# A change to a kernel

A Trainium2 kernel in Tile. Each change is traced through the code before it is run; then its result is given, and at the end why.

## The inputs

From the reference program:

~~~python
D_MODEL = 1024
BATCH = 1
SEQ = 2048
DEPTH = 1
DEC_BATCH = 1
DEC_SEQ = 2048
PAST_LEN = 128
HEAD_DIM = 64
A_HEADS = 8
A_KV_HEADS = 2
A_GROUP = A_HEADS // A_KV_HEADS
B_HEADS = 8
A_WIDTH = A_HEADS * HEAD_DIM
A_KV_WIDTH = A_KV_HEADS * HEAD_DIM
B_WIDTH = B_HEADS * HEAD_DIM
MIX_WIDTH = A_WIDTH + B_WIDTH
WINDOW = 128
A_BLOCK = 128
ROT_DIM = HEAD_DIM // 4
ROPE_THETA = 500000.0
GRID_W = 64
NA_ROWS_MAX = 8
NA_COLS = 16
NA_COL_BLOCK = 16
NA_KEY_COLS = 32
NA_N_COL_BLOCKS = GRID_W // NA_COL_BLOCK
PLE_DIM = 256
EPS = 1e-6
IN_WIDTHS = (A_WIDTH, A_KV_WIDTH, A_KV_WIDTH, A_WIDTH, B_WIDTH, B_WIDTH, B_WIDTH, B_WIDTH)
IN_WIDTH = sum(IN_WIDTHS)
IN_SPLITS = [int(v) for v in np.cumsum(IN_WIDTHS)[:-1]]
kernel_name = 'hymba_style_window_gqa_neighbourhood_encoder'
_drawn_inputs = setup_inputs
def setup_inputs(seed: int = 0) -> dict:
    key = jax.random.key(seed)
    ks = jax.random.split(key, 16)
    f32 = jnp.float32
    nrm = jax.random.normal
    return {
        'x_prompt': nrm(ks[0], (BATCH, SEQ, D_MODEL), f32),
        'x_sample': nrm(ks[1], (DEC_BATCH, DEC_SEQ, D_MODEL), f32),
        'p_prompt': nrm(ks[2], (DEPTH, BATCH, SEQ, PLE_DIM), f32),
        'p_sample': nrm(ks[3], (DEPTH, DEC_BATCH, DEC_SEQ, PLE_DIM), f32),
        'norm_w': 1.0 + 0.02 * nrm(ks[4], (DEPTH, D_MODEL), f32),
        'w_in': nrm(ks[5], (DEPTH, D_MODEL, IN_WIDTH), f32) * D_MODEL ** -0.5,
        'q_norm_a': 1.0 + 0.02 * nrm(ks[6], (DEPTH, HEAD_DIM), f32),
        'k_norm_a': 1.0 + 0.02 * nrm(ks[7], (DEPTH, HEAD_DIM), f32),
        'sink_a': 0.5 * nrm(ks[8], (DEPTH, A_HEADS), f32),
        'q_norm_b': 1.0 + 0.02 * nrm(ks[9], (DEPTH, HEAD_DIM), f32),
        'k_norm_b': 1.0 + 0.02 * nrm(ks[10], (DEPTH, HEAD_DIM), f32),
        'rpb_b': 0.1 * nrm(ks[11], (DEPTH, B_HEADS, 2 * NA_ROWS_MAX - 1, 2 * NA_COLS - 1), f32),
        'w_out': nrm(ks[12], (DEPTH, MIX_WIDTH, D_MODEL), f32) * MIX_WIDTH ** -0.5,
        'w_ple': nrm(ks[13], (DEPTH, PLE_DIM, D_MODEL), f32) * PLE_DIM ** -0.5,
        'w_ple_gate': nrm(ks[14], (DEPTH, D_MODEL, D_MODEL), f32) * D_MODEL ** -0.5,
    }
def setup_inputs(seed=0):
    import zlib
    import numpy as np
    out = dict(_drawn_inputs(seed))
    spreads = {}
    factors = {'norm_w': 8.0,
     'q_norm_a': 8.0,
     'k_norm_a': 8.0,
     'sink_a': 8.0,
     'q_norm_b': 8.0,
     'k_norm_b': 8.0,
     'rpb_b': 8.0,
     'p_prompt': 3.543,
     'p_sample': 3.551,
     'w_ple': 3.537,
     'w_ple_gate': 5.069}
    for name, (base, spread) in spreads.items():
        noise = np.random.default_rng([zlib.crc32(name.encode()), seed]).standard_normal(out[name].shape)
        drawn = base * np.exp(spread * noise) if base else spread * noise
        out[name] = jnp.asarray(drawn.astype(out[name].dtype))
    for name, factor in factors.items():
        out[name] = (out[name] * factor).astype(out[name].dtype)
    return out
~~~

## The kernel

This version passes the check below. Parts that the changes do not touch are left out, as marked.

~~~python
# ... lines 1 to 5 stand in the diff
from concourse import mybir
from concourse.masks import make_identity
F32 = mybir.dt.float32
F32R = mybir.dt.float32r
I32 = mybir.dt.int32
AF = mybir.ActivationFunctionType
ALU = mybir.AluOpType
AX = mybir.AxisListType
SEQ = 2048
DM = 1024
NT = SEQ // 128
KT = DM // 128
HD = 64
# ... lines 19 to 32 left out
def bias_offsets():
    off, pos = {}, 0
    for b in (0, 1, 3):
        for cb in (0, 1, 3):
            _, nr, _, nc_, _ = window(b, cb)
            off[(row_type(b), col_type(cb))] = (pos, nr * nc_)
            pos += 4 * nr * nc_
    return off, pos
BIAS_OFF, BIAS_COLS = bias_offsets()
PSB = {"pj": 3, "sc": 3, "ms": 2}
PSM = {"pt": "sc"}
SB = 5
KA = 12
# ... lines 46 to 51 stand in the diff
    (0.00, 1, "sc", 0), (0.06, 1, "sc", 1), (0.10, 0, "po", 0), (0.14, 1, "sc", 2), (0.18, 0, "po", 1),
    (0.24, 1, "sc", 3), (0.28, 0, "po", 2), (0.30, 0, "fin", 0), (0.50, 1, "prep", 0),
    (0.75, 1, "pt", 0), (0.83, 1, "pt", 1), (0.90, 1, "pt", 2),
)
PLAN_B = (
    (0.00, 1, "sc", 0), (0.03, 1, "sc", 1), (0.07, 1, "sc", 2), (0.09, 0, "po", 2), (0.11, 1, "sc", 3), (0.16, 0, "po", 3),
    (0.24, 0, "fin", 0), (0.35, 1, "prep", 0),
    (0.45, 1, "pt", 0), (0.52, 1, "pt", 1), (0.60, 1, "pt", 2), (0.66, 1, "po", 0), (0.74, 1, "pt", 3), (0.80, 1, "po", 1),
)
def emit(ctx, tc, io):
    nc = tc.nc
    dram = ctx.enter_context(tc.tile_pool(name="dram", bufs=1, space=bass.MemoryType.DRAM))
    cp = ctx.enter_context(tc.tile_pool(name="const", bufs=1))
    pp = ctx.enter_context(tc.tile_pool(name="psum", bufs=2, space=bass.MemoryType.PSUM))
    def ptile(shape, tag, name):
        tag = PSM.get(tag, tag)
        return pp.tile(shape, F32, tag=tag, name=name, bufs=PSB[tag])
    ident = cp.tile([128, 128], F32, tag="ident", name="ident")
    make_identity(nc, ident)
    nw = cp.tile([128, KT], F32, tag="nw", name="nw")
    nc.sync.dma_start(nw, io["norm_w"])
# ... lines 73 to 77 left out
    wk = cp.tile([128, 2], F32, tag="wk", name="wk")
    wkt = cp.tile([128, 4], F32, tag="wkt", name="wkt")
    nc.sync.dma_start(wkt, io["qk_norms"])
    nc.vector.tensor_tensor(out=wk[:, 0:1], in0=wkt[:, 0:1], in1=wkt[:, 1:2], op=ALU.mult)
    nc.vector.tensor_tensor(out=wk[:, 1:2], in0=wkt[:, 2:3], in1=wkt[:, 3:4], op=ALU.mult)
    nc.vector.tensor_scalar_mul(wk, wk, 0.125)
    nc.vector.memset(wk[0:16, 0:1], 0.125)
    nc.vector.memset(wk[64:80, 0:1], 0.125)
    main = ctx.enter_context(tc.tile_pool(name="main", bufs=1))
    oa_d = [dram.tile([512, SEQ], F32, tag=f"oa_d{s}", name=f"oa_d{s}") for s in range(2)]
    ob_d = [dram.tile([4, 128, 4, 4, 128], F32, tag=f"ob_d{s}", name=f"ob_d{s}") for s in range(2)]
    ms_d = dram.tile([2 * SEQ], F32, tag="ms_d", name="ms_d")
    def rsqrt(pool, v, y, n, tag):
# ... lines 91 to 94 left out
        nc.vector.tensor_scalar(out=y.bitcast(I32), in0=i2, scalar1=-1, scalar2=0x5F3759DF,
                                op0=ALU.mult, op1=ALU.add)
        for _ in range(3):
            nc.vector.scalar_tensor_tensor(out=a, in0=y, scalar=-0.5, in1=y, op0=ALU.mult, op1=ALU.mult)
            nc.vector.tensor_tensor(out=a, in0=a, in1=v, op=ALU.mult)
            nc.vector.scalar_tensor_tensor(out=y, in0=a, scalar=1.5, in1=y, op0=ALU.add, op1=ALU.mult)
    copies = []
    def copied(src, rows, width):
        n = src.shape[1]
        d = dram.tile([rows, n], F32, tag=src.tensor.name + "_c", name=src.tensor.name + "_c")
        copies.extend((d[128 * j:128 * j + 128, c:c + width], src[128 * j:128 * j + 128, c:c + width])
                      for c in range(0, n, width) for j in range(rows // 128))
        return d
    def split_w(w, raw, sc):
        if sc is not None:
            nc.scalar.activation(w[:, 0], raw, AF.Copy, scale=sc)
            nc.vector.scalar_tensor_tensor(out=w[:, 1], in0=raw, scalar=sc, in1=w[:, 0].bitcast(F32),
                                           op0=ALU.mult, op1=ALU.subtract)
        else:
            nc.scalar.copy(w[:, 0], raw)
            nc.vector.tensor_tensor(out=w[:, 1], in0=raw, in1=w[:, 0].bitcast(F32), op=ALU.subtract)
    def load_w(pool, tag, src, c0, nk, scaled):
        ws = []
        for j in range(nk):
            w = pool.tile([128, 2, 512], F32R, tag=f"{tag}{j}", name=f"{tag}{j}", bufs=1)
            raw = w[:, 1].bitcast(F32)
            nc.sync.dma_start(raw, src[128 * j:128 * j + 128, c0:c0 + 512])
            split_w(w, raw, nw[:, j:j + 1] if scaled else None)
            ws.append(w)
        return ws
    def load_first(j0, w, src):
        n = w[0].shape[-1]
        st = main.tile([128, 2, 512], F32, tag="p_t", name="ws", bufs=3)
        nc.sync.dma_start(st[:, :, :n], src.rearrange("(j p) c -> p j c", p=128))
        for i in range(2):
            split_w(w[i], st[:, i, :n], nw[:, j0 + i:j0 + i + 1])
    last_pe = []
    def pinned(ins):
        if last_pe:
            tc.add_manual_dep(ins.ins, last_pe.pop().name,
                              mybir.DependencyInfo(mybir.DependencyClass.NoSync, mybir.DependencyReason.DATA),
                              reason="tensor engine order")
        last_pe.append(ins.ins)
    def mm(out, lhsT, rhs, start, stop):
        pinned(nc.tensor.matmul(out, lhsT, rhs, start=start, stop=stop))
    def tr(out, in_):
        pinned(nc.tensor.transpose(out, in_, ident))
    def project(ps, xr, w, cost):
        for k in range(KT):
            for i, (a, b) in enumerate(((0, 0), (0, 1), (1, 0))):
                mm(ps, xr[:, a, k, :], w(k, b), k == 0 and i == 0, k == KT - 1 and i == 2)
                yield cost
    def softmax(i, ps, n, bias, sm):
        s = main.tile([128, 512], F32, tag="s", name="s", bufs=SB)
        nc.vector.tensor_tensor_reduce(out=s[:, :n], in0=ps[:, :n], in1=bias, scale=1.0, scalar=-3.0e38,
                                       op0=ALU.add, op1=ALU.max, accum_out=sm["mx"][:, i:i + 1])
        sm["s"].append(s)
    def sm_tiles():
        return {"s": [], **{k: ap.tile([128, 4], F32, tag=k, name=k, bufs=3) for k in ("mx", "nm", "den", "rd")}}
    def exps(sm, n, fct, gs, sink=None):
# ... lines 155 to 157 left out
        else:
            nc.vector.scalar_tensor_tensor(out=nm, in0=mx, scalar=-1.0, in1=sink[1], op0=ALU.mult, op1=ALU.min)
# ... lines 160 to 162 left out
        if sink is not None:
            es = ap.tile([128, 4], F32, tag="es", name="es", bufs=3)
            nc.vector.tensor_tensor(out=es, in0=sink[0], in1=nm, op=ALU.add)
            nc.scalar.activation(es, es, AF.Exp)
            nc.vector.tensor_tensor(out=den, in0=den, in1=es, op=ALU.add)
# ... lines 168 to 170 left out
        nc.gpsimd.tensor_tensor(out=g2, in0=gs.rearrange("p (h d) -> p h d", h=4),
                                in1=rd.unsqueeze(2).broadcast_to([128, 4, HD]), op=ALU.mult)
        return g2.rearrange("p h d -> p (h d)")
    def split_q(pqt, q1, q2):
        for e in range(2):
            a, z = 64 * e, 64 - 64 * e
            nc.scalar.copy(q1[e][a:a + 64], pqt[a:a + 64])
            nc.vector.tensor_tensor(out=q2[e][a:a + 64], in0=pqt[a:a + 64], in1=q1[e][a:a + 64].bitcast(F32),
                                    op=ALU.subtract)
            nc.scalar.copy(q1[e][z:z + 64], pqt[a:a + 64])
# ... lines 181 to 190 left out
    def load_next():
        key = next(loads, None)
        if key is not None:
            kind, f, i = key
            staged[key] = main.tile([128, 512], F32, tag="stage", name="st" + kind, bufs=2)
            if kind == "n":
                s, t = divmod(f, NT)
                src = io["x_n"][s][128 * t:128 * t + 128]
            else:
                src = io["x_a"][f] if f < 2 * NT else io["x_b"][f % (2 * NT)]
            nc.sync.dma_start(staged[key], src[:, 512 * i:512 * i + 512])
    xt, stats = {}, {}
    def split(f, i):
        if f >= 6 * NT:
            return
        if i == 0:
            xt[f] = main.tile([128, 2, KT, 128], F32R, tag="xr", name="xr", bufs=2)
        raw = staged.pop(("x", f, i)).rearrange("p (k t) -> p k t", k=4)
        hi, lo = (xt[f][:, a, 4 * i:4 * i + 4] for a in range(2))
        nc.scalar.copy(hi, raw)
        nc.gpsimd.tensor_tensor(out=lo, in0=raw, in1=hi.bitcast(F32), op=ALU.subtract)
        load_next()
    def square(f, i):
# ... lines 214 to 222 left out
        if i == 1:
# ... lines 224 to 226 left out
            ms = ms_a[:, f:f + 1]
            nc.vector.tensor_scalar(out=ms, in0=ssq[:, 10:11], scalar1=ssq[:, 11:12], scalar2=1.0 / DM,
                                    op0=ALU.add, op1=ALU.mult)
            nc.vector.tensor_scalar(out=ee, in0=ms, scalar1=EPS, scalar2=EPS * EPS, op0=ALU.mult, op1=ALU.add)
    load_next()
    load_next()
    split(0, 0)
    split(0, 1)
    def big(shape, dt, name):
        return ap.tile(shape, dt, tag="big", name=name, bufs=3)
    wx = big([128, KT, 2, 256], F32R, "wx")
    w_q, w_g = ([main.tile([128, 2, 512], F32R, tag=f"{t}{j}", name=f"{t}{j}", bufs=1) for j in range(KT)]
                for t in ("wa", "wb"))
    for j in range(0, KT, 2):
        load_first(j, [wx[:, j + i] for i in range(2)], io["w_in"][128 * j:128 * j + 256, 0:256])
    square(0, 0)
    square(0, 1)
    split(1, 0)
    split(1, 1)
    for c, w in ((256, w_q), (768, w_g)):
        for j in range(0, KT, 2):
            load_first(j, w[j:j + 2], io["w_in"][128 * j:128 * j + 256, c:c + 512])
    w_in_c = copied(io["w_in"][:, 1280:3328], DM, 1024)
    w_out_c = copied(io["w_out"], DM, 1024)
    w_ple_c = copied(io["w_ple"], 256, 1024)
    w_gate_c = copied(io["w_gate"], DM, 1024)
    snk = ap.tile([128, 2, 8], F32, tag="snk", name="snk")
    nc.sync.dma_start(snk[:, 0, :], io["sink"].partition_broadcast(128))
    nc.vector.tensor_scalar_mul(snk[:, 1, :], snk[:, 0, :], -1.0)
    cs = main.tile([128, 2, NT, 16], F32, tag="s", name="cs", bufs=SB)
    nc.sync.dma_start(cs, io["rope"])
    rw = ap.tile([128, 4, 16], F32, tag="rw", name="rw")
    nc.sync.dma_start(rw, io["rope_w"].partition_broadcast(128))
    tab = [ap.tile([128, 2, NT, 16], F32, tag="vp", name=f"tab{i}", bufs=3) for i in range(2)]
    for i in range(4):
        nc.vector.tensor_tensor(out=tab[i // 2][:, i % 2], in0=cs[:, i % 2],
                                in1=rw[:, i].unsqueeze(1).broadcast_to([128, NT, 16]), op=ALU.mult)
    mask = ap.tile([128, 384], F32, tag="vp", name="mask", bufs=3)
    nc.sync.dma_start(mask, io["band"])
    ks_a = big([128, 2, SEQ], F32R, "ks_a")
    vv = big([128, NT, 2, 2, HD], F32R, "vv")
    q2s = []
    for i in range(2):
        t = ap.tile([128, 2, 512], F32R, tag=f"q2{i}", name=f"q2{i}")
        nc.gpsimd.memset(t[64:128, 0].bitcast(F32), 0.0)
        nc.gpsimd.memset(t[0:64, 1].bitcast(F32), 0.0)
        q2s.append(t)
    ks_b, w_b, held = [], {}, {}
    v_d = {(half, s): dram.tile([32, 64, 4, 2, HD], F32, tag=f"v_d{half}{s}", name=f"v_d{half}{s}")
# ... lines 276 to 287 stand in the diff
                                op=ALU.add, axis=AX.X)
        vr = ap.tile([128, 11], F32, tag="vr", name="vr", bufs=2)
        y = ap.tile([128, 12], F32, tag="y", name="y", bufs=4)
        nc.vector.tensor_scalar(out=vr[:, 8:10], in0=ssq[:, 8:10], scalar1=1.0 / HD, scalar2=ee,
                                op0=ALU.mult, op1=ALU.add)
        nc.vector.tensor_scalar(out=vr[:, 10:11], in0=ms, scalar1=EPS, scalar2=None, op0=ALU.add)
        rsqrt(ap, vr[:, 8:11], y[:, 8:11], 3, "rqk")
        nc.vector.tensor_scalar_mul(y[:, 11:12], y[:, 10:11], 0.5)
        kt = ap.tile([128, 4, HD], F32, tag="kt", name="kt", bufs=2)
        nc.vector.tensor_tensor(out=kt[:, 0:2, :], in0=pk[:, 0:128].rearrange("p (h d) -> p h d", d=HD),
                                in1=y[:, 8:10].unsqueeze(2).broadcast_to([128, 2, HD]), op=ALU.mult)
        pv = pk[:, 128:256].rearrange("p (h d) -> p h d", d=HD)
        nc.scalar.activation(vv[:, t, :, 0, :], pv, AF.Copy, scale=y[:, 10:11])
        nc.vector.scalar_tensor_tensor(out=vv[:, t, :, 1, :], in0=pv, scalar=y[:, 10:11],
                                       in1=vv[:, t, :, 0, :].bitcast(F32), op0=ALU.mult, op1=ALU.subtract)
        def rope(v, n, tb):
            r = ap.tile([128, 2, 8, 16], F32, tag="vr_", name="r", bufs=2)
            cb_ = tab[tb][:, 0, t, :].unsqueeze(1).broadcast_to([128, n, 16])
            sb_ = tab[tb][:, 1, t, :].unsqueeze(1).broadcast_to([128, n, 16])
            nc.gpsimd.tensor_tensor(out=r[:, 0, :n], in0=v[:, :, 0:16], in1=cb_, op=ALU.mult)
            nc.gpsimd.tensor_tensor(out=r[:, 1, :n, 0:8], in0=v[:, :, 8:16], in1=sb_[:, :, 0:8], op=ALU.mult)
# ... lines 309 to 318 stand in the diff
        nc.vector.tensor_reduce(out=ssq[:, 0:8], in_=sq.rearrange("p (h d) -> p h d", d=HD), op=ALU.add, axis=AX.X)
        nc.vector.tensor_scalar(out=vr[:, 0:8], in0=ssq[:, 0:8], scalar1=1.0 / HD, scalar2=ee,
                                op0=ALU.mult, op1=ALU.add)
        rsqrt(ap, vr[:, 0:8], y[:, 0:8], 8, "rqa")
        q = ap.tile([128, 8, HD], F32, tag="qg", name="q", bufs=6)
# ... lines 324 to 332 stand in the diff
                pkt = ptile([128, 128], "ms", "pkt")
                tr(pkt, kt[:, 0:2, :].rearrange("p h d -> p (h d)"))
                for e in range(2):
                    a, z = 64 * e, 64 - 64 * e
                    c = slice(128 * t, 128 * t + 128)
                    nc.scalar.activation(ks_a[a:a + 64, e, c], pkt[a:a + 64], AF.Copy, scale=wk[a:a + 64, 0:1])
                    nc.vector.scalar_tensor_tensor(out=ks_a[z:z + 64, e, c], in0=pkt[a:a + 64], scalar=wk[a:a + 64, 0:1],
                                                   in1=ks_a[a:a + 64, e, c].bitcast(F32), op0=ALU.mult, op1=ALU.subtract)
        gs = ap.tile([128, 512], F32, tag="qg", name="gs", bufs=6)
        nc.scalar.activation(gs, pg, AF.Tanh, scale=y[:, 11:12])
        nc.vector.scalar_tensor_tensor(out=gs, in0=gs, scalar=1.0, in1=pg, op0=ALU.add, op1=ALU.mult)
        held[f] = q, gs, y
        if t == NT - 1:
            reorder_stats(s)
    def reorder_stats(s):
        c = slice(NT * s, NT * s + NT)
        nc.sync.dma_start(ms_d[s * SEQ:(s + 1) * SEQ].rearrange("(t p) -> p t", p=128), ms_a[:, c])
        rows = ms_d.rearrange("(r k c) -> r k c", k=4, c=16)
        for i in range(NT * s, NT * s + NT):
            nc.sync.dma_start(ms_b[:, i:i + 1], rows[8 * (i // 4):8 * (i // 4) + 8, i % 4, :])
        nc.vector.tensor_scalar(out=ep_b[:, c], in0=ms_b[:, c], scalar1=EPS, scalar2=EPS * EPS,
                                op0=ALU.mult, op1=ALU.add)
        nc.vector.tensor_scalar(out=ms_b[:, c], in0=ms_b[:, c], scalar1=EPS, scalar2=None, op0=ALU.add)
        rsqrt(ap, ms_b[:, c], rs_b[:, c], NT, "rsb")
        nc.vector.tensor_scalar_mul(hr_b[:, c], rs_b[:, c], 0.5)
    def prep_a(f):
        q = held[f][0]
        pqt = ptile([128, 512], "ms", "pqt")
        for i in range(4):
            tr(pqt[:, 128 * i:128 * i + 128], q[:, 2 * i:2 * i + 2, :].rearrange("p h d -> p (h d)"))
        q1 = [ap.tile([128, 512], F32R, tag="q1", name="q1", bufs=3) for _ in range(2)]
        return split_q(pqt, q1, [q2s[f % 2][:, e] for e in range(2)])
    def unit_a(f, kv):
        s, t = divmod(f, NT)
        _, gs, y = held[f]
# ... lines 368 to 371 left out
        def sc(i):
            ps = ptile([128, 512], "sc", "sc")
            for j, q in enumerate(qs[f]):
                mm(ps[:, :n], q[kv][:, 128 * i:128 * i + 128], ks_a[:, kv, 128 * k0:128 * k1], j == 0, j == 1)
            softmax(i, ps, n, mask[:, m0:m0 + n], sm)
# ... lines 377 to 379 left out
        def pt(j):
            if j >= k1 - k0:
                return
            pt = ptile([128, 4, 128], "pt", "pt")
            for i in range(4):
                tr(pt[:, i, :], sm["s"][i][:, 128 * j:128 * j + 128])
            pr = main.tile([128, 2, 512], F32R, tag="p_t", name="pr", bufs=3)
            pf = pt.rearrange("p h q -> p (h q)")
            nc.scalar.copy(pr[:, 0], pf)
            nc.vector.tensor_tensor(out=pr[:, 1], in0=pf, in1=pr[:, 0].bitcast(F32), op=ALU.subtract)
            prs.append(pr)
        def po(j):
            if j == 0:
                got["po"] = ptile([128, 512], "ms", "po")
            if j < k1 - k0:
                v = vv[:, k0 + j, kv].rearrange("p a d -> p (a d)")
                for i in range(2):
                    mm(got["po"], v, prs[j][:, i], j == 0 and i == 0, k0 + j == k1 - 1 and i == 1)
        def fin(_):
            pgt = ptile([128, 2, 128], "sc", "pgt")
            for i in range(2):
                tr(pgt[:, i, :], got["g2"][:, 128 * i:128 * i + 128])
            ot = ap.tile([128, 2, 128], F32, tag="ot", name="ot", bufs=2)
            ph2 = got["po"].rearrange("p (i e q) -> p e i q", e=2, q=128)
            for e in range(2):
                a, z = 64 * e, 64 - 64 * e
                nc.scalar.copy(ot[a:a + 64], ph2[z:z + 64, e])
                nc.vector.tensor_tensor(out=ot[a:a + 64], in0=ph2[a:a + 64, e], in1=ot[a:a + 64], op=ALU.add)
            nc.vector.tensor_tensor(out=ot, in0=pgt, in1=ot, op=ALU.mult)
            nc.sync.dma_start(oa_d[s].rearrange("(i p) q -> p i q", p=128)[:, 2 * kv:2 * kv + 2, 128 * t:128 * t + 128],
                              ot)
        return {"sc": sc, "pt": pt, "po": po, "fin": fin, "prep": lambda _: nxt(f) if kv else None}
    pending = []
    def keys_b(kt, b, cb):
        pkt = ptile([128, 2, 8, 16], "ms", "pktb")
        for i in range(2):
            tr(pkt[:, i].rearrange("p r c -> p (r c)"), kt[:, 2 * i:2 * i + 2, :].rearrange("p h d -> p (h d)"))
        for i in range(2):
            for e in range(2):
# ... lines 419 to 421 left out
                nc.scalar.activation(hi, pkt[a:a + 64, i], AF.Copy, scale=wk[a:a + 64, 1:2])
                nc.vector.scalar_tensor_tensor(out=lo, in0=pkt[a:a + 64, i], scalar=wk[a:a + 64, 1:2],
                                               in1=hi.bitcast(F32), op0=ALU.mult, op1=ALU.subtract)
    bt = []
    def proj_b(f):
        half, st = divmod(f - 2 * NT, 2 * NT)
        s, j = divmod(st, NT)
        b, cb = divmod(j, 4)
        if half not in w_b:
            w_b[half] = [load_w(main, t, w_in_c, 1024 * half + 512 * i, KT, True)
                         for i, t in enumerate(("wa", "wb"))]
        if not ks_b:
            ks_b.extend(big([128, 32, 2, 64], F32R, f"ks_b{i}") for i in range(2))
# ... lines 435 to 443 stand in the diff
        ssq = ap.tile([128, 8], F32, tag="ssq", name="ssqb", bufs=3)
        nc.vector.tensor_reduce(out=ssq, in_=sq.rearrange("p (h d) -> p h d", d=HD), op=ALU.add, axis=AX.X)
        vr = ap.tile([128, 8], F32, tag="vr", name="vrb", bufs=2)
        y = ap.tile([128, 8], F32, tag="y", name="yb", bufs=4)
        nc.vector.tensor_scalar(out=vr, in0=ssq, scalar1=1.0 / HD, scalar2=ep_b[:, st:st + 1],
                                op0=ALU.mult, op1=ALU.add)
        rsqrt(ap, vr, y, 8, "rqb")
        qg = ap.tile([128, 2, 4, HD], F32, tag="qg", name="qg", bufs=6)
        kt = ap.tile([128, 4, HD], F32, tag="kt", name="kb", bufs=2)
# ... lines 453 to 461 stand in the diff
                if f < 2 * NT + 2:
                    pending.append((kt, b, cb))
                else:
                    keys_b(kt, b, cb)
        v = ap.tile([128, 4, 2, HD], F32R, tag="sq", name="vb", bufs=2)
        vp = pv[:, 0:256].rearrange("p (h d) -> p h d", d=HD)
        nc.scalar.activation(v[:, :, 0, :], vp, AF.Copy, scale=rs_b[:, st:st + 1])
        nc.vector.scalar_tensor_tensor(out=v[:, :, 1, :], in0=vp, scalar=rs_b[:, st:st + 1],
                                       in1=v[:, :, 0, :].bitcast(F32), op0=ALU.mult, op1=ALU.subtract)
        nc.sync.dma_start(v_d[half, s][8 * b:8 * b + 8, 16 * cb:16 * cb + 16], v.bitcast(F32))
        gs = qg[:, 1].rearrange("p h d -> p (h d)")
        nc.scalar.activation(gs, pv[:, 256:512], AF.Tanh, scale=hr_b[:, st:st + 1])
        nc.vector.scalar_tensor_tensor(out=gs, in0=gs, scalar=1.0, in1=pv[:, 256:512], op0=ALU.add, op1=ALU.mult)
        held[f] = qg[:, 0], gs
    def prep_b(f):
        q = held[f][0]
        pqt = ptile([128, 256], "ms", "pqtb")
        for i in range(2):
            tr(pqt[:, 128 * i:128 * i + 128], q[:, 2 * i:2 * i + 2, :].rearrange("p h d -> p (h d)"))
        q1 = ap.tile([128, 2, 256], F32R, tag="q1", name="q1b", bufs=3)
        return split_q(pqt, [q1[:, e] for e in range(2)], [q2s[f % 2][:, e, :256] for e in range(2)])
    bt = []
    def unit_b(f):
        half, st = divmod(f - 2 * NT, 2 * NT)
        s, j = divmod(st, NT)
        b, cb = divmod(j, 4)
        _, gs = held[f]
# ... lines 489 to 491 left out
        if cb != 2:
            off, _ = BIAS_OFF[(row_type(b), col_type(cb))]
            if not bt:
                bt.append(big([128, 2, 4, 512], F32, "bias"))
            bt.append(bt[0][:, len(bt) % 2])
            nc.sync.dma_start(bt[-1][:, :, :n], io["bias"][half][:, off:off + 4 * n].rearrange("p (h n) -> p h n", h=4))
# ... lines 498 to 504 left out
        def sc(h):
            ps = ptile([128, 512], "sc", "scb")
            for j, q in enumerate(qs[f]):
                mm(ps[:, :n].rearrange("p (r c) -> p r c", c=ncol), q[h % 2][:, 128 * (h // 2):128 * (h // 2) + 128],
                   ks_b[h // 2][:, r0:r0 + nr, h % 2, c0:c0 + ncol], j == 0, j == 1)
            softmax(h, ps, n, bias[:, h, :n], sm)
            if h == 3:
                got["g2"] = exps(sm, n, hr_b[:, st:st + 1], gs)
        def pt(x):
            h = (0, 2, 1, 3)[x]
            pt = ptile([128, 512], "pt", "ptb")
            for j in range(nch):
                tr(pt[:kc, 128 * j:128 * j + 128], sm["s"][h][:, kc * j:kc * j + kc])
            p_t = main.tile([128, 4, 2, 128], F32R, tag="p_t", name="p_t", bufs=3)
            pf = pt[:kc, :128 * nch].rearrange("p (j q) -> p j q", q=128)
            nc.scalar.copy(p_t[:kc, :nch, 0], pf)
            nc.vector.tensor_tensor(out=p_t[:kc, :nch, 1], in0=pf, in1=p_t[:kc, :nch, 0].bitcast(F32),
                                    op=ALU.subtract)
            p_ts.append(p_t)
        def po(x):
            h = (0, 2, 1, 3)[x]
            e, i = h % 2, h // 2
            if i == 0:
                got["po"] = ptile([128, 2, 256], "ms", "pob")
# ... lines 529 to 531 left out
            for j in range(nch):
                mm(po[:, i, :], vw[j][:kc, h, :], p_ts[x][:kc, j].rearrange("p a q -> p (a q)"),
                   j == 0, j == nch - 1)
            if i == 1:
                a, z = 64 * e, 64 - 64 * e
                pq = po.rearrange("p i (a q) -> p i a q", a=2)
                nc.scalar.copy(ot[a:a + 64], pq[z:z + 64])
                nc.vector.tensor_tensor(out=ot[a:a + 64], in0=pq[a:a + 64], in1=ot[a:a + 64], op=ALU.add)
        def fin(_):
            pgt = ptile([128, 2, 128], "sc", "pgtb")
            for i in range(2):
                tr(pgt[:, i, :], got["g2"][:, 128 * i:128 * i + 128])
            o_t = ap.tile([128, 2, 128], F32, tag="o_t", name="o_tb", bufs=2)
            nc.gpsimd.tensor_tensor(out=o_t, in0=got["ot"][:, :, 0], in1=got["ot"][:, :, 1], op=ALU.add)
# ... lines 546 to 551 stand in the diff
            qs[f + 1] = prep_a(f + 1) if f + 1 < 2 * NT else prep_b(f + 1)
    def filler(f):
        return proj_a(f) if f < 2 * NT else proj_b(f)
    def drain(gen, count=10 ** 9):
        for _ in range(count):
            if next(gen, None) is None:
                return
# ... lines 559 to 569 stand in the diff
    for f in range(6 * NT):
        in_a = f < 2 * NT
# ... lines 572 to 591 stand in the diff
                    prev[act](i)
            prev = None
# ... lines 594 to 685 stand in the diff
    return np.where((k >= q) & (k <= q + 256), 0.0, NEG).astype(np.float32)
def _rope():
    inv = np.power(500000.0, -np.arange(0, 16, 2, dtype=np.float64) / 16).astype(np.float32)
    ang = np.arange(SEQ, dtype=np.float32)[:, None] * inv[None, :]
# ... lines 690 to 692 left out
def _bias_index():
    parts = []
    qr, qc = np.arange(128) // 16, np.arange(128) % 16
    for b in (0, 1, 3):
        for cb in (0, 1, 3):
            r0, nr, c0, ncol, _ = window(b, cb)
# ... lines 699 to 704 left out
            parts.append((idx, ok))
    return parts
def kernel(x_prompt, x_sample, p_prompt, p_sample, norm_w, w_in, q_norm_a, k_norm_a, sink_a,
           q_norm_b, k_norm_b, rpb_b, w_out, w_ple, w_ple_gate):
    import concourse.bacc as bacc
    from concourse.bass_utils import run_bass_kernel_spmd
    f = lambda a: np.ascontiguousarray(np.asarray(a))
    xs = [f(x_prompt)[0], f(x_sample)[0]]
    w_in = f(w_in)[0]
    x_all = np.stack(xs)
    x_a = x_all.reshape(2, NT, 128, KT, 128).transpose(0, 1, 4, 3, 2).reshape(2 * NT, 128, DM)
    x_b = x_all.reshape(2, 4, 8, 4, 16, KT, 128).transpose(0, 1, 3, 6, 5, 2, 4).reshape(2 * NT, 128, DM)
# ... lines 717 to 720 left out
    qa, ka, qb, kb = (f(a)[0] for a in (q_norm_a, k_norm_a, q_norm_b, k_norm_b))
    qk_norms = np.stack([np.concatenate([a, a]) for a in (qa, ka, qb, kb)], 1)
    sw = lambda a: np.concatenate([a[8:16], a[0:8]])
    rope_w = np.stack([qa[:16], sw(qa), ka[:16], sw(ka)])
    rpb = f(rpb_b)[0].reshape(8, 15 * 31)
    bias = []
    for half in range(2):
        cols = []
        for idx, ok in _bias_index():
            for h in range(4 * half, 4 * half + 4):
                cols.append(np.where(ok, rpb[h][idx], np.float32(NEG)))
# ... lines 732 to 741 left out
    io = {n: nc.dram_tensor(n, a.shape, mybir.dt.from_np(a.dtype), kind="ExternalInput").ap() for n, a in arrays.items()}
    io["y_t"] = nc.dram_tensor("y_t", (2, DM, SEQ), F32, kind="ExternalOutput").ap()
# ... lines 744 to 748 left out
~~~

## The check

Each version is built for the chip and then run in the instruction-level simulator with its race detector on. The run must end, and the outputs must be finite and agree with the reference within bounds. A version can fail by a data race, a semaphore race, a deadlock, NaN or inf, wrong values, a read of memory that it has not written, or a refusal by the build. The simulator fills memory that was never written with NaN and refuses most reads of bytes that still belong to an earlier tile. Tile gives a tile its slot at its first write; tiles of one tag take their slots in the order in which the code first writes them, while other ready work may be reordered; a deadlock over slots is found when the kernel is built.

## Change 1, to the kernel above

~~~diff
--- before.py
+++ after.py
@@ -1,5 +1,5 @@
 from contextlib import ExitStack
-from itertools import chain
+from itertools import chain, islice
 import numpy as np
 import concourse.bass as bass
 import concourse.tile as tile
@@ -46,6 +46,10 @@
 PQ = (0, 4)
 PG = (0, 4)
 PB = (26, 30)
+TAIL = 9600
+TW = 256
+NU = SEQ // TW
+AHEAD = 4
 CP = 2
 KB = 23
 PLAN_A = (
@@ -276,12 +280,13 @@
            for half in range(2) for s in range(2)}
     HQ = {PQ[0]: (square, 0), PQ[1]: (square, 1)}
     HG = {PG[0]: (split, 0), PG[1]: (split, 1)}
+    last = {2 * NT - 2: 50, 4 * NT - 2: 25, 6 * NT - 2: 25}
     HX = {PB[0]: 0, PB[1]: 1}
     def proj_a(f):
         s, t = divmod(f, NT)
         xr, ms, (ssq, ee) = xt.pop(f), ms_a[:, f:f + 1], stats.pop(f)
         pk = ptile([128, 256], "pj", "pk")
-        yield from project(pk, xr, lambda k, b: wx[:, k, b, :], 0.112)
+        yield from project(pk, xr, lambda k, b: wx[:, k, b, :], 112)
         sq2 = ap.tile([128, 512], F32, tag="sq", name="sq2", bufs=2)
         nc.scalar.activation(sq2[:, :128], pk[:, 0:128], AF.Square)
         nc.vector.tensor_reduce(out=ssq[:, 8:10], in_=sq2[:, :128].rearrange("p (h d) -> p h d", d=HD),
@@ -309,10 +314,13 @@
             nc.gpsimd.tensor_tensor(out=r[:, 1, :n, 8:16], in0=v[:, :, 0:8], in1=sb_[:, :, 8:16], op=ALU.mult)
             nc.gpsimd.tensor_tensor(out=v[:, :, 0:16], in0=r[:, 0, :n], in1=r[:, 1, :n], op=ALU.add)
         rope(kt[:, 0:2, :], 2, 1)
+        yield 0
         pq = ptile([128, 512], "pj", "pq")
-        for i, c in enumerate(project(pq, xr, lambda k, b: w_q[k][:, b, :], 0.215)):
+        for i, c in enumerate(project(pq, xr, lambda k, b: w_q[k][:, b, :], 215)):
             if i in HQ and f > 0:
                 HQ[i][0](f + 1, HQ[i][1])
+            if i - 10 in HG and f in last:
+                HG[i - 10][0](f + 1, HG[i - 10][1])
             yield c
         sq = ap.tile([128, 512], F32, tag="sq", name="sq", bufs=2)
         nc.scalar.activation(sq, pq, AF.Square)
@@ -324,9 +332,10 @@
         nc.vector.tensor_tensor(out=q, in0=pq.rearrange("p (h d) -> p h d", d=HD),
                                 in1=y[:, 0:8].unsqueeze(2).broadcast_to([128, 8, HD]), op=ALU.mult)
         rope(q, 8, 0)
+        yield 0
         pg = ptile([128, 512], "pj", "pg")
-        for i, c in enumerate(project(pg, xr, lambda k, b: w_g[k][:, b, :], 0.215)):
-            if i in HG and f > 0:
+        for i, c in enumerate(project(pg, xr, lambda k, b: w_g[k][:, b, :], 215)):
+            if i in HG and f > 0 and f not in last:
                 HG[i][0](f + 1, HG[i][1])
             yield c
             if i == KA:
@@ -435,9 +444,10 @@
         w_qk, w_vg = w_b[half]
         xr = xt.pop(f)
         pk = ptile([128, 512], "pj", "pqk")
-        for i, c in enumerate(project(pk, xr, lambda k, b: w_qk[k][:, b, :], 0.215)):
-            if i in HX:
-                split(f + 1, HX[i])
+        for i, c in enumerate(project(pk, xr, lambda k, b: w_qk[k][:, b, :], 215)):
+            at = i + 24 if f in last else i
+            if at in HX:
+                split(f + 1, HX[at])
             yield c
         sq = ap.tile([128, 512], F32, tag="sq", name="sqb", bufs=2)
         nc.scalar.activation(sq, pk, AF.Square)
@@ -453,9 +463,10 @@
         for dst, c in ((kt, 4), (qg[:, 0], 0)):
             nc.vector.tensor_tensor(out=dst, in0=pk[:, 64 * c:64 * c + 256].rearrange("p (h d) -> p h d", d=HD),
                                     in1=y[:, c:c + 4].unsqueeze(2).broadcast_to([128, 4, HD]), op=ALU.mult)
+        yield 0
         pv = ptile([128, 512], "pj", "pvg")
-        for i, c in enumerate(project(pv, xr, lambda k, b: w_vg[k][:, b, :], 0.215)):
-            if i + 24 in HX:
+        for i, c in enumerate(project(pv, xr, lambda k, b: w_vg[k][:, b, :], 215)):
+            if i + 24 in HX and f not in last:
                 split(f + 1, HX[i + 24])
             yield c
             if i == KB:
@@ -546,6 +557,81 @@
             nc.vector.tensor_tensor(out=o_t, in0=pgt, in1=o_t, op=ALU.mult)
             nc.sync.dma_start(ob_d[s][b, :, 2 * half:2 * half + 2, cb, :], o_t)
         return {"sc": sc, "pt": pt, "po": po, "fin": fin, "prep": lambda _: nxt(f)}
+    tiles = [(s, u) for s in range(2) for u in range(NU)]
+    x1_d = dram.tile([AHEAD, 128, KT, TW], F32, tag="x1_d", name="x1_d")
+    w_o, o_st = [], {}
+    def fproj(ps, w, m, xs, nk, mm_):
+        for k in range(nk):
+            for i, (a, b) in enumerate(((0, 0), (1, 0), (0, 1))):
+                mm_(ps, w[m // 4][k][:, a, 128 * (m % 4):128 * (m % 4) + 128], xs(k, b),
+                    start=(k == 0 and i == 0), stop=(k == nk - 1 and i == 2))
+                yield 108
+    def load_o(n, tail):
+        if n < len(tiles):
+            s, u = tiles[n]
+            o_st[n] = []
+            for i in range(2):
+                st = main.tile([128, 2, TW], F32, tag="stage", name="oa", bufs=2)
+                nc.sync.dma_start(st, oa_d[s].rearrange("(i j p) t -> i p j t", p=128, j=2)[i, :, :, TW * u:TW * u + TW])
+                o_st[n].append(st)
+            for i in range(2):
+                if tail:
+                    st = ap.tile([128, 2, 4, 64], F32, tag="sq", name="ob", bufs=2)
+                else:
+                    st = main.tile([128, 2, 4, 64], F32, tag="s", name="ob", bufs=SB)
+                nc.sync.dma_start(st.rearrange("p j c t -> p (j c) t"),
+                                  ob_d[s][u // 2].rearrange("p (i j) c t -> i p (j c) t", i=2)
+                                  [i, :, :, 64 * (u % 2):64 * (u % 2) + 64])
+                o_st[n].append(st)
+    def split_o(n):
+        o_r = [main.tile([128, 2, 2, 2, TW], F32R, tag="xr", name="o_r", bufs=2) for _ in range(2)]
+        st = o_st.pop(n)
+        for i in range(2):
+            nc.scalar.copy(o_r[0][:, i, 0], st[i])
+            nc.vector.tensor_tensor(out=o_r[0][:, i, 1], in0=st[i], in1=o_r[0][:, i, 0].bitcast(F32), op=ALU.subtract)
+        for i in range(2):
+            for j in range(2):
+                src = st[2 + i][:, j].rearrange("p k (r c) -> p k r c", c=16)
+                dst = [o_r[1][:, i, a, j].rearrange("p (r k c) -> p k r c", k=4, c=16) for a in range(2)]
+                nc.scalar.copy(dst[0], src)
+                nc.vector.tensor_tensor(out=dst[1], in0=src, in1=dst[0].bitcast(F32), op=ALU.subtract)
+        return lambda k, b: o_r[k // 4][:, k % 4 // 2, b, k % 2, :]
+    def out_ahead(n):
+        tail = n < AHEAD - 1
+        if not w_o:
+            w_o.extend(load_w(main, t, w_out_c, 512 * i, KT, False) for i, t in enumerate(("wa", "wb")))
+            load_o(n, tail)
+        xs = split_o(n)
+        if n != AHEAD - 2:
+            load_o(n + 1, tail)
+        for mp in range(4):
+            ps = ptile([128, 2, TW], "pj", "pout")
+            for kk in range(2):
+                yield from fproj(ps[:, kk, :], w_o, 2 * mp + kk, xs, KT, mm)
+            for kk in range(2):
+                if tail:
+                    ev = ap.tile([128, TW], F32, tag="kt", name="ev", bufs=2)
+                else:
+                    ev = main.tile([128, TW], F32, tag="s", name="ev", bufs=SB)
+                nc.scalar.copy(ev, ps[:, kk, :])
+                nc.sync.dma_start(x1_d[n, :, 2 * mp + kk, :], ev)
+    def out_proj(n, xs):
+        s, u = tiles[n]
+        for mp in range(4):
+            xm = main.tile([128, 2, TW], F32, tag="s", name="xm", bufs=SB)
+            for j in range(2):
+                nc.sync.dma_start(xm[:, :, 128 * j:128 * j + 128],
+                                  io["x_a"][s * NT + 2 * u + j][:, 256 * mp:256 * mp + 256]
+                                  .rearrange("p (k t) -> p k t", k=2))
+            if n < AHEAD:
+                ps = main.tile([128, 2, TW], F32, tag="s", name="x1", bufs=SB)
+                nc.sync.dma_start(ps, x1_d[n, :, 2 * mp:2 * mp + 2, :])
+            else:
+                ps = ptile([128, 2, TW], "pj", "pout")
+                for kk in range(2):
+                    drain(fproj(ps[:, kk, :], w_o, 2 * mp + kk, xs, KT, nc.tensor.matmul))
+            nc.vector.tensor_tensor(out=xm, in0=ps, in1=xm, op=ALU.add)
+            yield mp, xm
     qs = {}
     def nxt(f):
         if f + 1 < 6 * NT:
@@ -559,11 +645,18 @@
     square(1, 0)
     square(1, 1)
     first = [proj_a(0), proj_a(1)]
-    for count in (24, 24, 10 ** 9):
+    for count in (25, 25, 10 ** 9):
         for gen in first:
             drain(gen, count)
-    stream = chain(*(filler(f) for f in range(2, 6 * NT)))
-    drain(stream, 24)
+    def paired(f, n):
+        a, b = filler(f), filler(f + 1)
+        yield from islice(a, n)
+        yield from islice(b, n)
+        yield from a
+        yield from b
+    stream = chain(*(paired(f, last[f]) if f in last else filler(f) for f in range(2, 6 * NT) if f - 1 not in last),
+                   *(out_ahead(n) for n in range(AHEAD - 1)))
+    drain(stream, 25)
     done = 2
     nxt(-1)
     prev = None
@@ -572,20 +665,20 @@
         while done < f + (2 if in_a else 6) and done < 6 * NT:
             drain(stream, 48)
             done += 1
-        count, total = (72, 12.9) if done < 2 * NT else (48, 10.3)
+        total = 13008 if done < 2 * NT - 1 else 15480 if done < 2 * NT else 10320 if done < 6 * NT else TAIL
         done += 1
-        spent = 0.0
+        spent = 0
         for kv in range(2 if in_a else 1):
             unit = unit_a(f, kv) if in_a else unit_b(f)
             for part, now, act, i in sorted(PLAN_A if in_a else PLAN_B):
                 at = (kv + part) / (2 if in_a else 1)
-                while count and spent < at * total:
+                while spent < at * total:
                     spent += next(stream, total)
-                    count -= 1
                 if now or prev:
                     (unit if now else prev)[act](i)
             prev = unit
-        drain(stream, count)
+        while spent < total:
+            spent += next(stream, total)
         if f in (2 * NT - 1, 6 * NT - 1):
             for part, now, act, i in sorted(PLAN_A if in_a else PLAN_B):
                 if not now:
@@ -594,92 +687,50 @@
         if f == 2 * NT - 1:
             for p in pending:
                 keys_b(*p)
-    TW = 256
-    NU = SEQ // TW
-    AHEAD = 4
-    w_o = [load_w(main, t, w_out_c, 512 * i, KT, False) for i, t in enumerate(("wa", "wb"))]
-    x1_d = dram.tile([AHEAD, 128, KT, TW], F32, tag="x1_d", name="x1_d")
-    def fproj(ps, w, m, xs, nk):
-        for k in range(nk):
-            for i, (a, b) in enumerate(((0, 0), (1, 0), (0, 1))):
-                nc.tensor.matmul(ps, w[m // 4][k][:, a, 128 * (m % 4):128 * (m % 4) + 128], xs(k, b),
-                                 start=(k == 0 and i == 0), stop=(k == nk - 1 and i == 2))
-    def out_prep(s, u):
-        t0 = TW * u
-        o_r = [main.tile([128, 2, 2, 2, TW], F32R, tag="xr", name="o_r", bufs=2) for _ in range(2)]
-        raw = o_r[0].bitcast(F32)
-        for i in range(2):
-            nc.sync.dma_start(raw[:, i, 1], oa_d[s].rearrange("(i j p) t -> i p j t", p=128, j=2)[i, :, :, t0:t0 + TW])
-        nc.scalar.copy(o_r[0][:, :, 0], raw[:, :, 1])
-        nc.gpsimd.tensor_tensor(out=o_r[0][:, :, 1], in0=raw[:, :, 1], in1=raw[:, :, 0], op=ALU.subtract)
-        for i in range(2):
-            ob = main.tile([128, 2, 4, 64], F32, tag="s", name="ob", bufs=SB)
-            nc.sync.dma_start(ob.rearrange("p j c t -> p (j c) t"),
-                              ob_d[s][u // 2].rearrange("p (i j) c t -> i p (j c) t", i=2)
-                              [i, :, :, 64 * (u % 2):64 * (u % 2) + 64])
-            for j in range(2):
-                src = ob[:, j].rearrange("p k (r c) -> p k r c", c=16)
-                dst = [o_r[1][:, i, a, j].rearrange("p (r k c) -> p k r c", k=4, c=16) for a in range(2)]
-                nc.scalar.copy(dst[0], src)
-                nc.vector.tensor_tensor(out=dst[1], in0=src, in1=dst[0].bitcast(F32), op=ALU.subtract)
-        return o_r
-    def out_proj(s, u, o_r):
-        for mp in range(4):
-            xm = main.tile([128, 2, TW], F32, tag="s", name="xm", bufs=SB)
-            for j in range(2):
-                nc.sync.dma_start(xm[:, :, 128 * j:128 * j + 128],
-                                  io["x_a"][s * NT + 2 * u + j][:, 256 * mp:256 * mp + 256]
-                                  .rearrange("p (k t) -> p k t", k=2))
-            ps = ptile([128, 2, TW], "pj", "pout")
-            for kk in range(2):
-                fproj(ps[:, kk, :], w_o, 2 * mp + kk, lambda k, b: o_r[k // 4][:, k % 4 // 2, b, k % 2, :], KT)
-            nc.vector.tensor_tensor(out=xm, in0=ps, in1=xm, op=ALU.add)
-            yield mp, xm
-    tiles = [(s, u) for s in range(2) for u in range(NU)]
-    prep = out_prep(*tiles[0])
-    for u in range(AHEAD):
-        for mp, xm in out_proj(0, u, prep):
-            nc.sync.dma_start(x1_d[u, :, 2 * mp:2 * mp + 2, :], xm)
-        prep = out_prep(*tiles[u + 1])
     ab_stack.close()
     with tc.tile_pool(name="c", bufs=1) as op:
         w_p = [load_w(op, f"wp{i}", w_ple_c, 512 * i, 2, False) for i in range(2)]
         w_t = [load_w(op, f"wt{i}", w_gate_c, 512 * i, KT, False) for i in range(2)]
+        load_o(AHEAD - 1, False)
+        drain(out_ahead(AHEAD - 1))
+        def load_p(n):
+            s, u = tiles[n]
+            pt32 = main.tile([128, 2, TW], F32, tag="s", name="p32", bufs=SB)
+            nc.sync.dma_start(pt32, io["p_t"][s].rearrange("(k p) t -> p k t", p=128)[:, :, TW * u:TW * u + TW])
+            pr = main.tile([128, 2, 2, TW], F32R, tag="p_t", name="p_r", bufs=3)
+            nc.vector.tensor_copy(pr[:, 0], pt32)
+            nc.gpsimd.tensor_tensor(out=pr[:, 1], in0=pt32, in1=pr[:, 0].bitcast(F32), op=ALU.subtract)
+            return pr
+        pr, xs = load_p(0), None
         for n, (s, u) in enumerate(tiles):
-            if True:
-                t0 = TW * u
-                pt32 = main.tile([128, 2, TW], F32, tag="s", name="p32", bufs=SB)
-                nc.sync.dma_start(pt32, io["p_t"][s].rearrange("(k p) t -> p k t", p=128)[:, :, t0:t0 + TW])
-                pr = main.tile([128, 2, 2, TW], F32R, tag="p_t", name="p_r", bufs=3)
-                nc.vector.tensor_copy(pr[:, 0], pt32)
-                nc.gpsimd.tensor_tensor(out=pr[:, 1], in0=pt32, in1=pr[:, 0].bitcast(F32), op=ALU.subtract)
-                def stored():
-                    for mp in range(4):
-                        xm = main.tile([128, 2, TW], F32, tag="s", name="xm1", bufs=SB)
-                        nc.sync.dma_start(xm, x1_d[u, :, 2 * mp:2 * mp + 2, :])
-                        yield mp, xm
-                x_r = []
-                for mp, xm in (stored() if n < AHEAD else out_proj(s, u, prep)):
-                    xrr = op.tile([128, 2, 2, TW], F32R, tag=f"xr{mp}", name=f"xr{mp}", bufs=1)
-                    nc.scalar.copy(xrr[:, 0], xm)
-                    nc.gpsimd.tensor_tensor(out=xrr[:, 1], in0=xm, in1=xrr[:, 0].bitcast(F32), op=ALU.subtract)
-                    x_r.append(xrr)
-                if AHEAD <= n < len(tiles) - 1:
-                    prep = out_prep(*tiles[n + 1])
-                for mp in range(4):
-                    pl = ptile([128, 2, TW], "ms", "pple")
-                    for kk in range(2):
-                        fproj(pl[:, kk, :], w_p, 2 * mp + kk, lambda k, b: pr[:, b, k, :], 2)
-                    pg = ptile([128, 2, TW], "sc", "pgate")
-                    for kk in range(2):
-                        fproj(pg[:, kk, :], w_t, 2 * mp + kk, lambda k, b: x_r[k // 2][:, b, k % 2, :], KT)
-                    tg = main.tile([128, 2, TW], F32, tag="s", name="tg", bufs=SB)
-                    nc.scalar.activation(tg, pg, AF.Tanh, scale=0.5)
-                    nc.vector.scalar_tensor_tensor(out=tg, in0=tg, scalar=1.0, in1=pl, op0=ALU.add, op1=ALU.mult)
-                    nc.vector.scalar_tensor_tensor(out=tg, in0=tg, scalar=0.5, in1=x_r[mp][:, 0].bitcast(F32),
-                                                   op0=ALU.mult, op1=ALU.add)
-                    nc.gpsimd.tensor_tensor(out=tg, in0=tg, in1=x_r[mp][:, 1].bitcast(F32), op=ALU.add)
-                    nc.sync.dma_start(io["y_t"][s].rearrange("(m p) t -> p m t", p=128)[:, 2 * mp:2 * mp + 2, t0:t0 + TW], tg)
+            t0 = TW * u
+            x_r = []
+            for mp, xm in out_proj(n, xs):
+                xrr = op.tile([128, 2, 2, TW], F32R, tag=f"xr{mp}", name=f"xr{mp}", bufs=1)
+                nc.scalar.copy(xrr[:, 0], xm)
+                eng = nc.vector if n < AHEAD else nc.gpsimd
+                eng.tensor_tensor(out=xrr[:, 1], in0=xm, in1=xrr[:, 0].bitcast(F32), op=ALU.subtract)
+                x_r.append(xrr)
+            if n < len(tiles) - 1:
+                pr_next = load_p(n + 1)
+                if n + 1 >= AHEAD:
+                    xs = split_o(n + 1)
+                    load_o(n + 2, False)
+            for mp in range(4):
+                pl = ptile([128, 2, TW], "ms", "pple")
+                for kk in range(2):
+                    drain(fproj(pl[:, kk, :], w_p, 2 * mp + kk, lambda k, b: pr[:, b, k, :], 2, nc.tensor.matmul))
+                pg = ptile([128, 2, TW], "sc", "pgate")
+                for kk in range(2):
+                    drain(fproj(pg[:, kk, :], w_t, 2 * mp + kk, lambda k, b: x_r[k // 2][:, b, k % 2, :], KT, nc.tensor.matmul))
+                tg = main.tile([128, 2, TW], F32, tag="s", name="tg", bufs=SB)
+                nc.scalar.activation(tg, pg, AF.Tanh, scale=0.5)
+                nc.vector.scalar_tensor_tensor(out=tg, in0=tg, scalar=1.0, in1=pl, op0=ALU.add, op1=ALU.mult)
+                nc.vector.scalar_tensor_tensor(out=tg, in0=tg, scalar=0.5, in1=x_r[mp][:, 0].bitcast(F32),
+                                               op0=ALU.mult, op1=ALU.add)
+                nc.gpsimd.tensor_tensor(out=tg, in0=tg, in1=x_r[mp][:, 1].bitcast(F32), op=ALU.add)
+                nc.sync.dma_start(io["y_t"][s].rearrange("(m p) t -> p m t", p=128)[:, 2 * mp:2 * mp + 2, t0:t0 + TW], tg)
+            pr = pr_next
 def _band():
     q = np.arange(128)[:, None]
     k = np.arange(384)[None, :]
~~~

### Trace

1. Hunks in order.
 - Import of `islice`; constants `TAIL`, `TW`, `NU`, `AHEAD` move up.
 - `last = {30: 50, 62: 25, 94: 25}`. `proj_a` and `proj_b` yield integer costs, plus `yield 0` after each earlier projection's evacuation. `split(f+1)` moves earlier for f in `last` (tags `xr`, `stage`).
 - `load_o`, `split_o`, `out_ahead` and `out_proj` use tags `stage`, `sq`, `s`, `xr`, `kt`, `pj` and DRAM `x1_d`, `oa_d`, `ob_d`.
 - `paired` interleaves two projections; `stream` is the new chain.
 - The main loop is paced by cost, not by count.
 - The tail is rewritten with `load_p`, `split_o` and `out_proj`.

2. Generators. `drain` stops on None; a yielded 0 is not None. `islice(a, n)` leaves `a` paused and `yield from a` resumes it. The chain skips f = 31, 63, 95, because `paired` runs them. `mm_` is called with keywords that `mm` also names. These close.

3. Does `xt.pop(31)` find its tile? With f = 30, `pq` runs `square(31, ·)` at i = 0, 4 and `split(31, ·)` at i = 10, 14. All lie inside the first 50 items of `a`, before `b` starts. The order square, square, split, split is the old one, so the two `stage` slots keep their sequence. For f = 62, `at = i + 24` gives i = 2, 6 in `pk`, inside its 25 items. `split(64)` comes at `pv63` i = 2, when xr62's last readers (`pv62`) are already emitted. Two `xr` slots suffice.

4. PSUM `pj` has 3 slots. Each of pk30, pq30, pk31 and pq31 is evacuated before the `yield 0` that follows it. Tag `kt` holds kt30 and kt31 in two slots, both read at `KA` before kt32 is written. Closed.

5. Pacing in the first phase. 24·112 + 48·215 = 13008, so f = 0 consumes pq2, pg2, pk3 with no overshoot. f = 28 consumes pq30, pk31, pq31. f = 29 (`done` = 31) has 15480 = pg30, pg31, pk32. f = 30 takes pv32 and pk33, f = 31 takes pv33 and pk34. The write of kt34 comes after the last pk34 yield, so it is emitted after `pending` is flushed. `held[31]` exists before `prep_a(31)` in f = 30. No deadlock over `kt`.

6. Entry to phase B. At f = 32, `done` is 34, so `drain(stream, 48)` runs four times, 192 items. A `proj_b` now has 49 items. From 24 items into proj 34, the position is 216 = 4·49 + 20: 20 steps into pk38. Formerly it was 24. Each later unit pulls 10320 = 48 costed steps, so at the start of unit f the stream stands 20 steps into proj f+6. Proj f+5 is then complete, which is what `done < f + 6` expresses.

7. Does that still hold through a pair? Start of f = 55: pk61 at 20. It consumes 4 of pk61, 24 of pv61, 20 of pk62. f = 56 consumes 4 of pk62, the 0, 24 of pk63, the 0, and 20 of pv62. At the start of f = 57 the stream is at 20 of 24 in pv62, so proj 62 is not complete.

8. Does unit 57 need proj 62? For f = 57, `st` = 25: s = 1, j = 9, b = 2, cb = 1. For f = 62, j = 14: b = 3, cb = 2. `window` is left out, but the reference constants give 8 neighbour rows, 16 neighbour columns and `NA_KEY_COLS = 32`: queries in columns 16–31 reach past column 31, and rows 16–23 reach past row 23. The read `ks_b[h // 2][:, r0:r0 + nr, h % 2, c0:c0 + ncol]` therefore covers block (3, 2), consistent with the f+6 rule.

9. When are its keys emitted? `keys_b` stands at `if i == KB` with KB = 23, after the 24th pv yield, so it runs on the pull after that yield. In PLAN_B, `sc 0` at 0.00 pulls nothing. `sc 1` at 0.03 needs 309.6, two pulls (430): pv62 at 22. `sc 2` at 0.07 needs 722, four pulls: pv62 at 24, keys still unemitted. `sc 3` at 0.11 needs 1135, six pulls: `keys_b` runs on the fifth. Thus heads 0, 1 and 2 read the keys that s = 0 left in `ks_b`. Tile orders accesses by emission, so the later write merely waits for these reads; no race.

10. What of the values V? `v_d[half, s]` is a separate DRAM tile per half and s. Block (3, 2) of `v_d[0, 1]` is written only by proj 62, after its `keys_b`. `vw` is used in `po` as `vw[j]`. `sc` and `pt` are printed whole and do not fill it, and only three lines of `po` are hidden, where `po` and `ot` must also be bound. So the fill stands most plausibly in the hidden body at unit creation, before any pull for f = 57. That DMA would read DRAM never written, which the simulator fills with NaN. The deciding lines are left out. If the fill is later, the stale keys of step 9 still give wrong finite values.

11. Second pair in this half of the heads: f = 89 with 94 repeats the pattern, on `v_d[1, 1]`. Unit 58 needs 63, and by then 116 steps have passed against 96 for the pair, so it is fine.

12. Remaining places. `out_ahead(0)` reads `ob_d[0]`, whose last writers are units up to 79, emitted long before. `x1_d[0..2]` is written in the stream and `x1_d[3]` by the drain before the tail loop. `n != AHEAD - 2` skips the prefetch at n = 2, and `load_o(3)` is called explicitly; at n = 3 `load_o(4)` runs, and `split_o(4)` pops it. `nc.vector` and `nc.gpsimd` operands in the tail lie in SBUF, and the Trainium skill's ban on GpSimd touching PSUM is not met there: `xm` is SBUF.

13. Weighing: the emission order of unit 57 before proj 62 is fixed by the arithmetic and holds on every schedule. Stale keys are certain given the window. The unwritten V block appears in the same unit, and NaN would overshadow finite errors. The forecast is failure, NaN most likely, with wrong values as the alternative.

Verdict before the run: it produces NaN or inf (chance of passing: 9 in 100).

### Result

The version produced NaN or inf.

~~~text
NonfiniteError: v_d01_243 has 16384 nan elements, 25%
~~~

## Trying a fix

Step 10: `v_d01` is `v_d[0, 1]`; 25% fits 8 of 32 key columns, 32 to 39, likely unit 57's window. Five costed pulls must precede `unit_b(57)`, likewise 89. Separately, pacing emits 40 + 6·89 = 574 of 576 `out_ahead` steps, so the last `x1_d[2]` stores need a final drain.

~~~diff
--- before.py
+++ after.py
@@ -669,4 +669,7 @@
         done += 1
         spent = 0
+        if not in_a and f + 5 in last:
+            while spent < 5 * 215:
+                spent += next(stream, total)
         for kv in range(2 if in_a else 1):
             unit = unit_a(f, kv) if in_a else unit_b(f)
@@ -688,4 +691,5 @@
             for p in pending:
                 keys_b(*p)
+    drain(stream)
     ab_stack.close()
     with tc.tile_pool(name="c", bufs=1) as op:
~~~

At units 57 and 89 four pulls finish `pvg`, and the fifth emits the keys and V store and starts the partner's. The 1075 is charged to the unit, so later positions stay. `pj` has a slot for the partner, since the first `pqk` is already evacuated. The final drain writes the rest of `x1_d[2]`. Remaining risks are slot order around `qg` and some hidden fault in the rewritten tail; passing is likely. Chance of passing: 84 in 100.

The patched version gave wrong values.

~~~text
output 0 (1, 2048, 1024): relative error 8.817e-06 (under 2e-2 is asked for); farthest at (0, 1865, 671): 84.64108276367188 for 84.70167541503906
output 1 (1, 2048, 1024): relative error 1.062e-01 (under 2e-2 is asked for); farthest at (0, 1773, 624): 33.57991027832031 for -102.73253631591797
~~~

### A second try, on top of the first

The first try cured the NaN; a fault that it hid now shows. Output 1 is 1.062e-01 off, farthest at token 1773, which is A tile 13, unit 29. The band mask lets it use keys of tile 14, that is `proj_a(30)`. `paired(30, 50)` puts pk31 and pq31 before pg30, so unit 29 starts at the end of pq31. `ks_a` for 30 is written at `KA` = 12 of pg30, on its 14th pull. `sc 3` of kv = 0 needs only 0.12·15480 = 1858, nine pulls, so heads 0 to 3 take the keys s = 0 left there. Output 0 has no such pair. The repair must emit those keys before `unit_a(29, 0)`: 14 costed pulls, charged to the unit, keep the pairing and all later positions.

~~~diff
--- before.py
+++ after.py
@@ -669,6 +669,6 @@
         done += 1
         spent = 0
-        if not in_a and f + 5 in last:
-            while spent < 5 * 215:
+        if f + (1 if in_a else 5) in last:
+            while spent < (14 if in_a else 5) * 215:
                 spent += next(stream, total)
         for kv in range(2 if in_a else 1):
~~~

For unit 29 the loop takes the `yield 0`, then 14 steps of pg30; the last emits the key copies of tile 14 before any score reads them. The 3010 counts against 15480, so unit 30 starts where it did. Unit 30's keys of 31 already precede it, and units 57 and 89 are unchanged. The early pulls add one `ms` tile and one `pj` tile when both tags have room, and no `qg` tile beyond `q` of 31. A further hidden fault is unlikely. Chance of passing: 92 in 100.

The patched version passed the check.

The run confirms NaN and wrong values gone; the patched version was not run on a chip. The patch cures both faults at their source, while pairing and later positions stay. It gives up spreading 14 steps of pg30, and five at units 57 and 89, through their units. 14 and 5 are fixed counts, the 14 to be changed with `KA`. That the fill stands in `unit_b` was a guess. The key range `k0`, `k1` of `unit_a` is also on left-out lines; that unit 29 reads tile 14 rests on the band mask and on the run. The final drain was not tested alone.

## Why change 1 failed

Accesses are ordered as they are emitted: a read emitted ahead of its write does not wait for it, and a later write to those bytes waits for the read instead. Before the change each projection in the stream ran whole. With 48 steps for each B unit, `proj_b(f + 5)` was complete when unit f was made; with 72 for each A unit up to 29, the keys of tile f + 1 were in `ks_a` before `unit_a(f, 0)`. `paired` moves the later projection's matmuls in front of the earlier one's second or third group, so the position in the stream no longer shows that the earlier is complete.

Unwritten scratch shows as NaN, while `ks_a`, filled by the earlier sequence, gives finite wrong scores. A chip would be harmed too, since the V load takes whatever bytes the DRAM holds (not run).

The trace in hindsight. The forecast of the failing version was right. Step 7's count (pv62 at 20) decided it, and step 10 named the unwritten V block.

False steps:
- Step 1: "constants `TAIL`, `TW`, `NU`, `AHEAD` move up". `TAIL` is new.
- Step 6: "Each later unit pulls 10320 = 48 costed steps". Unit 89 takes 28 steps of 215 and 40 of 108, and units 90 to 95 are paced by `TAIL`.
- Step 11: "Second pair in this half of the heads". f = 94 gives half 1, the other half.
- Step 12: "`nc.vector` and `nc.gpsimd` operands in the tail lie in SBUF". `nc.vector` reads `pl`, and `ps` for n ≥ 4, from PSUM.
- Step 12: "`x1_d[0..2]` is written in the stream". The last two matmuls and, behind them, the copies and stores to `x1_d[2, :, 6:8, :]` are left behind without the final drain.

Step 5 followed the A pair and had the order right, but never asked which keys unit 29 needs; the second run showed that fault. Step 8 asked that question of the B pair alone.

Steps 8 and 10 leaned on left-out lines: the window and the fill. The runs agree with a fill that precedes proj 62's store in the failing version. The stale B keys of steps 9 and 13 are cured by the same five pulls, since the fifth emits `keys_b` as well as the store; neither part was run by itself.

To carry over. When generator stages are interleaved or gain extra yields, find the position at each consumer's creation, for every pair and every tensor that it reads, and recount any drain; code after a last yield runs only on the next pull.
